# A change to a kernel

A Trainium2 kernel in raw Bass. Each change is traced through the code before it is run; then its result is given, and at the end why.

## The inputs

From the reference program:

~~~python
D_MODEL = 2048
BATCH = 1
SEQ = 256
DEPTH = 1
N_META = 16
RWKV_HEAD = 64
RWKV_HEADS = D_MODEL // RWKV_HEAD
RWKV_DIM = RWKV_HEADS * RWKV_HEAD
DECAY_LORA = 96
ICL_LORA = 96
GATE_LORA = 256
DECAY_SCALE = math.exp(-0.5)
GN_EPS = 64e-5
POOL_WINDOWS = (2, 4, 8, 16)
POOL_GROUPS = len(POOL_WINDOWS)
POOL_DIM = D_MODEL // 2
POOL_GROUP_DIM = POOL_DIM // POOL_GROUPS
N_BRANCHES = 2
RWKV_SPLITS = (RWKV_DIM, RWKV_DIM, RWKV_DIM, DECAY_LORA, ICL_LORA, GATE_LORA)
RWKV_COLS = sum(RWKV_SPLITS)
IN_COLS = RWKV_COLS + POOL_DIM + N_BRANCHES * D_MODEL
PEER_HEADS = 8
PEER_TOPK = 16
N_KEYS = 128
N_EXPERTS = N_KEYS * N_KEYS
PEER_KEY_DIM = 256
PEER_HALF = PEER_KEY_DIM // 2
PEER_BLOCK = 128
DN_ALPHA = (2.0 * DEPTH) ** 0.25
DN_BETA = (8.0 * DEPTH) ** -0.25
LN_EPS = 1e-5
kernel_name = 'hybrid_rwkv7_pool_peer_deepnorm'
_drawn_inputs = setup_inputs
def setup_inputs(seed: int = 0) -> dict:
    key = jax.random.key(seed)
    ks = iter(jax.random.split(key, 40))
    nrm = lambda shape, scale: jax.random.normal(next(ks), shape, jnp.float32) * scale
    uni = lambda shape, lo, hi: jax.random.uniform(next(ks), shape, jnp.float32, lo, hi)
    L, D = DEPTH, D_MODEL
    return {
        'x': nrm((BATCH, SEQ, D), 1.0),
        'meta_tokens': nrm((N_META, D), 1.0),
        'ln_in_g': 1.0 + nrm((D,), 0.05),
        'ln_in_b': nrm((D,), 0.05),
        'w_in': nrm((L, D, IN_COLS), D ** -0.5),
        'mu_shift': uni((L, RWKV_COLS), 0.0, 1.0),
        'w0': uni((L, RWKV_DIM), -4.0, 2.0),
        'w_w2': nrm((L, DECAY_LORA, RWKV_DIM), DECAY_LORA ** -0.5),
        'a0': nrm((L, RWKV_DIM), 0.5),
        'w_a2': nrm((L, ICL_LORA, RWKV_DIM), ICL_LORA ** -0.5),
        'w_g2': nrm((L, GATE_LORA, RWKV_DIM), GATE_LORA ** -0.5),
        'k_k': 0.85 + nrm((L, RWKV_DIM), 0.05),
        'k_a': 1.0 + nrm((L, RWKV_DIM), 0.05),
        'r_k': nrm((L, RWKV_HEADS, RWKV_HEAD), 0.1),
        'gn_g': 1.0 + nrm((L, RWKV_DIM), 0.05),
        'gn_b': nrm((L, RWKV_DIM), 0.05),
        'w_pool': nrm((L, POOL_GROUPS, POOL_GROUP_DIM, POOL_GROUP_DIM), POOL_GROUP_DIM ** -0.5),
        'pool_scale': 1.0 + nrm((L, POOL_DIM), 0.1),
        'b_gate': nrm((L, N_BRANCHES, D), 0.1),
        'w_branch_a': nrm((L, RWKV_DIM, D), RWKV_DIM ** -0.5),
        'w_branch_b': nrm((L, POOL_DIM, D), POOL_DIM ** -0.5),
        'w_out': nrm((L, D, D), DN_BETA * D ** -0.5),
        'ln1_g': 1.0 + nrm((L, D), 0.05),
        'ln1_b': nrm((L, D), 0.05),
        'w_q_peer': nrm((L, D, PEER_HEADS * PEER_KEY_DIM), D ** -0.5),
        'sub_keys': nrm((L, 2, N_KEYS, PEER_HALF), PEER_HALF ** -0.5),
        'u_table': nrm((L, N_EXPERTS, D), D ** -0.5),
        'v_table': nrm((L, N_EXPERTS, D), DN_BETA),
        'ln2_g': 1.0 + nrm((L, D), 0.05),
        'ln2_b': nrm((L, D), 0.05),
    }
def setup_inputs(seed=0):
    import zlib
    import numpy as np
    out = dict(_drawn_inputs(seed))
    spreads = {}
    factors = {}
    for name, (base, spread) in spreads.items():
        noise = np.random.default_rng([zlib.crc32(name.encode()), seed]).standard_normal(out[name].shape)
        drawn = base * np.exp(spread * noise) if base else spread * noise
        out[name] = __import__('jax').numpy.asarray(drawn.astype(out[name].dtype))
    for name, factor in factors.items():
        out[name] = (out[name] * factor).astype(out[name].dtype)
    return out
~~~

## The kernel

This version passes the check below. Parts that the changes do not touch are left out, as marked.

~~~python
import concourse.bass as bass
from concourse import mybir
from contextlib import ExitStack
import numpy as np
F32 = mybir.dt.float32
I32 = mybir.dt.int32
U32 = mybir.dt.uint32
F32R = mybir.dt.float32r
ALU = mybir.AluOpType
ACT = mybir.ActivationFunctionType
AX = mybir.AxisListType
P = 128
D = 2048
KT = D // P
META = 16
SEQ = 256
T = META + SEQ
TT = SEQ // P
HEAD = 64
PAIRS = D // P
CH = 64
NCH = 5
TP = NCH * CH
# ... lines 24 to 34 left out
HEADS = 8
TOPK = 16
N_KEYS = 128
ALPHA = 2.0 ** 0.25
LEVELS = 6
C_ID, C_ONES, C_SCAN, C_SU, C_IU, C_M1, C_IST = 0, 128, 256, 576, 640, 704, 768
# ... lines 41 to 62 left out
class Core:
    def __init__(self, nc, ctx):
        self.nc, self.ctx, self.sems = nc, ctx, []
    def sem(self, name):
        s = self.nc.alloc_semaphore(name)
        self.sems.append(s)
        return s
    def release_sems(self):
# ... lines 71 to 78 stand in the diff
    if not isinstance(value, int) or value > 0:
        eng.wait_ge(sem, value)
def leading_bits(nc, high, x):
    return nc.vector.tensor_copy(high.bitcast(F32R), x)
def rest_bits(eng, low, x, high):
    return eng.tensor_tensor(low.bitcast(F32R), x, high, ALU.subtract)
def split(nc, high, low, x):
    leading_bits(nc, high, x)
    nc.vector.drain()
# ... lines 88 to 91 left out
        mm = nc.tensor.matmul(out, a.bitcast(F32R), b.bitcast(F32R), start=start and n == 0, stop=stop and n == 2)
    return mm
def input_stage(k, w):
    nc = k.nc
    with ExitStack() as ctx:
        xm = k.sb("x_meta", [META, D], ctx=ctx)
        gam = k.sb("ln_in_gamma", [P, D], ctx=ctx)
        bet = k.sb("ln_in_beta", [P, D], ctx=ctx)
        raw = k.sb("raw_vectors", [P, 2, P], ctx=ctx)
        stats = k.sb("ln_stats", [P, 3, 4, 6], ctx=ctx)
        mv = k.sb("ln_mean_var", [P, 3, 2], ctx=ctx)
        rs = k.sb("ln_rstd", [P, 3, 2], ctx=ctx)
        tp = [k.ps(f"turn{i}", [P, 512], ctx) for i in range(4)]
        pv = k.ps("turn_vectors", [P, 256], ctx)
        s_zero, s_rest = k.sem("in_zero"), k.sem("in_rest")
        s_x0, s_const, s_x, s_raw = k.sem("in_x0"), k.sem("in_const"), k.sem("in_x"), k.sem("in_raw")
        s_gb, s_var, s_rstd, s_h = k.sem("in_gamma_beta"), k.sem("in_var"), k.sem("in_rstd"), k.sem("in_h")
        s_turn, s_out, s_pv = k.sem("in_turned"), k.sem("in_evacuated"), k.sem("in_vectors_turned")
        ident = k.const[:, C_ID:C_ID + P]
        tiles = [(xm[:, :], META, 0), (k.h[:, 0, :], P, META), (k.h[:, 1, :], P, META + P)]
        block = ctx.enter_context(nc.Block())
        @block.sync
        def _(sp):
            sp.dma_start(k.h[:, 0, :], w["x"][0, 0:P, :]).then_inc(s_x0, 16)
            sp.dma_start(k.h[:, 1, :], w["x"][0, P:SEQ, :]).then_inc(s_x, 16)
            sp.dma_start(xm[:], w["meta_tokens"]).then_inc(s_x, 16)
            sp.dma_start(gam[:], w["ln_in_g"].rearrange("(a d) -> a d", a=1).to_broadcast((P, D))).then_inc(s_gb, 16)
            sp.dma_start(bet[:], w["ln_in_b"].rearrange("(a d) -> a d", a=1).to_broadcast((P, D))).then_inc(s_gb, 16)
            sp.dma_start(k.const[:], w["consts"]).then_inc(s_const, 16)
            src = w["w_in"][0].rearrange("(k p) c -> p k c", p=P)
            for g in range(4):
                sp.dma_start(k.lora_raw[:, 4 * g:4 * g + 4, :], src[:, 4 * g:4 * g + 4, LORA0:POOL0]).then_inc(k.s_lora_w[g], 16)
        @block.gpsimd
        def _(pool):
# ... lines 126 to 129 left out
            rows = [mu] + [w[n][0].rearrange("(r c) -> r c", c=P) for n in ("w0", "a0", "k_k", "k_a")]
# ... lines 131 to 216 left out
        wh, wt = (k.sb(f"lora_weights{n}", [P, KT, POOL0 - LORA0], ctx=ctx) for n in ("_high", "_rest"))
        pp = [k.ps(f"lora_project{i}", [P, T], ctx) for i in range(len(k.lora_tiles))]
        s_w, s_split = k.s_lora_w, k.sem("lora_split")
        s_mm, s_own, s_mix = k.sem("lora_projected"), k.sem("lora_own"), k.sem("lora_mixed")
        block = ctx.enter_context(nc.Block())
        @block.tensor
        def _(pe):
            for g in range(4):
                pe.wait_ge(s_split, g + 1)
                for i, (c0, n) in enumerate(k.lora_tiles):
                    for kt in range(4 * g, 4 * g + 4):
                        mm = product(nc, pp[i][0:n, :], [x[:, kt, c0 - LORA0:c0 - LORA0 + n] for x in (wh, wt)],
                                     (k.hT_high[:, kt, :], k.hT[:, kt, :]), kt == 0, kt == KT - 1)
                    if g == 3:
                        mm.then_inc(s_mm, 1)
        @block.vector
        def _(dve):
            for g in range(4):
                dve.wait_ge(s_w[g], 16)
                split(nc, *(x[:, 4 * g:4 * g + 4, :] for x in (wh, wt, raw))).then_inc(s_split, 1)
            for i, (_, n) in enumerate(k.lora_tiles):
                dve.wait_ge(s_own, i + 1)
                nc.vector.scalar_tensor_tensor(out=k.lora[0:n, i, 1:T], in0=pp[i][0:n, 0:T - 1], scalar=k.mu_lora[0:n, i:i + 1],
                                               in1=k.lora[0:n, i, 1:T], op0=ALU.mult, op1=ALU.add).then_inc(s_mix, 1)
        @block.scalar
        def _(act):
            for i, (_, n) in enumerate(k.lora_tiles):
                act.wait_ge(s_mm, i + 1)
                nc.scalar.activation(k.lora[0:n, i, :], pp[i][0:n, :], ACT.Copy, scale=k.om_lora[0:n, i:i + 1]).then_inc(s_own, 1)
            for i, f in ((0, ACT.Tanh), (2, ACT.Sigmoid), (3, ACT.Sigmoid)):
                act.wait_ge(s_mix, i + 1)
                n = k.lora_tiles[i][1]
                nc.scalar.activation(k.lora[0:n, i, :], k.lora[0:n, i, :], f)
# ... lines 250 to 261 left out
def rwkv_stage(k, w):
    nc = k.nc
    with ExitStack() as ctx:
        sb = lambda name, shape: k.sb(name, shape, ctx=ctx)
        two = lambda name, shape: [sb(f"{name}{i}", shape) for i in range(2)]
        HK = KT // 2
        raw, wh, wt = ([sb(f"w_in{n}{i}", [P, HK, P]) for i in range(2)] for n in ("", "_high", "_rest"))
# ... lines 269 to 275 left out
        gate, bon = sb("gate", [P, SEQ]), sb("bonus", [P, SEQ])
# ... lines 277 to 298 left out
        ident = k.const[:, C_ID:C_ID + P]
# ... lines 300 to 310 left out
            def step(b, par, lo, hi):
                for name, i in ORDER:
                    if lo <= STAGE[name] <= hi and name in units:
                        units[name](i, b - STAGE[name], (par + STAGE[name]) % 2)
# ... lines 315 to 321 left out
        W = w["w_in"][0].rearrange("(k p) c -> p k c", p=P)
        Wg = w["w_g2"][0].rearrange("(j p) c -> p j c", p=P)
        block = ctx.enter_context(nc.Block())
        @block.sync
        def _(sp):
            def load(b, first=False):
                for u in range(6):
                    if u > 1 or not first:
                        wait(sp, q["split"], b * 6 + u - 1)
                    sp.dma_start(raw[u % 2][:], W[:, u % 2 * HK:u % 2 * HK + HK, bass.ds(b * P + u // 2 * D, P)]).then_inc(q[f"w_in{u % 2}"], 16)
                if not first:
                    wait(sp, q["lora_mm"], b * 3)
                for dst, src in ((ww2[:], w["w_w2"][0][:, bass.ds(b * P, P)]), (wa2[:], w["w_a2"][0][:, bass.ds(b * P, P)]),
                                 (wg2[:], Wg[:, :, bass.ds(b * P, P)])):
                    sp.dma_start(dst, src).then_inc(q["lora_w"], 16)
            load(0, True)
            with sp.Fori(1, PAIRS) as b:
                load(b)
# ... lines 340 to 348 left out
                pool.sem_inc(q["seen"], 1)
# ... lines 350 to 403 left out
                nc.tensor.matmul(low[:, 0:TP], ones, sq[:], start=True, stop=True).then_inc(q["norm"], 1)
# ... lines 405 to 495 left out
                nc.tensor.matmul(var_ps, ones, ysq[:], start=True, stop=True).then_inc(q["var"], 1)
# ... lines 497 to 640 left out
                n.tensor_tensor(xs[:], xs[:], mask(C_IST, NCH), ALU.add).then_inc(q["X"], 1)
# ... lines 642 to 670 left out
                    n.tensor_tensor(xs[:, c0:], xs[:, c0:], c3(inv[2][:, add]), ALU.add).then_inc(q["X"], 1)
# ... lines 672 to 714 left out
def norm_stats(nc, x, n, stats, mv, rs):
    for j in range(4):
        nc.vector.bn_stats(stats[0:n, j, :], x[:, 512 * j:512 * (j + 1)])
    return norm_variance(nc, n, stats, mv, rs)
# ... lines 719 to 739 left out
def row_broadcast(v):
    return v.rearrange("(a d) -> a d", a=1).to_broadcast((P, D))
def pool_stage(k, w):
# ... lines 743 to 745 left out
    with ExitStack() as ctx:
        HK = KT // 2
        raw = k.sb("pool_weights", [P, KT, gd], ctx=ctx)
        wh, wt = ([k.sb(f"pool_weights{n}{i}", [P, KT, gd], ctx=ctx) for i in range(2)] for n in ("_high", "_rest"))
# ... lines 750 to 755 left out
        s_w, s_wm = [k.sem("pool_w0"), k.sem("pool_w1")], k.sem("pool_wm")
        s_split, s_rest = k.sem("pool_split"), k.sem("pool_rest")
        s_u, s_uc, s_pd, s_m, s_y = k.sem("pool_u"), k.sem("pool_uc"), k.sem("pool_d"), k.sem("pool_m"), k.sem("pool_y")
        src = w["w_in"][0].rearrange("(k p) c -> p k c", p=P)
        block = ctx.enter_context(nc.Block())
        @block.sync
        def _(sp):
            for g in range(groups):
                for h in range(2):
                    wait(sp, s_split, 2 * (g - 1) + h + 1)
                    sp.dma_start(raw[:, h * HK:(h + 1) * HK], src[:, h * HK:(h + 1) * HK, POOL0 + g * gd:POOL0 + (g + 1) * gd]).then_inc(s_w[h], 16)
                if g == 0:
                    for h in range(groups):
                        sp.dma_start(wm[:, h, :, :], w["w_pool"][0, h].rearrange("(j p) d -> p j d", p=P)).then_inc(s_wm, 16)
# ... lines 770 to 844 left out
def merge_stage(k, w):
    nc = k.nc
    with ExitStack() as ctx:
        HK = KT // 2
        halves = [(n, h) for n, kts in enumerate((KT, KT, KT, KT // 2)) for h in range(kts // HK)]
        raw, wh, wt = ([k.sb(f"merge_w{n}{i}", [P, HK, P], ctx=ctx) for i in range(2)] for n in ("", "_high", "_rest"))
# ... lines 851 to 853 left out
        ps = [[k.ps(f"merge_ps{i}{n}", [P, 512], ctx) for n in range(4)] for i in range(2)]
        s_w, s_split, s_y = [k.sem(f"merge_w{i}") for i in range(2)], k.sem("merge_split"), k.sem("merge_y_split")
        s_half = k.sem("merge_half")
        s_gate = [k.sem(f"merge_gate{i}") for i in range(2)]
        s_load = k.sem("merge_load")
        s_bias, s_done = k.sem("merge_bias"), [k.sem(f"merge_done{i}") for i in range(2)]
        W = w["w_in"][0].rearrange("(k p) c -> p k c", p=P)
# ... lines 861 to 863 left out
        block = ctx.enter_context(nc.Block())
# ... lines 865 to 903 left out
        def _(act):
            def step(m, first=False):
                wait(act, s_bias, m + 1)
                for i in range(2):
                    for n in range(2):
                        wait(act, s_half, m * 14 + 7 * i + 2 * n + 2)
                        nc.scalar.activation(gt[i][:, n, :], ps[i][n][:, 0:SEQ], ACT.Sigmoid, bias=bias[:, 2 * n + i:2 * n + i + 1]).then_inc(s_gate[i], 1)
            step(0, True)
            with act.Fori(1, STEPS) as m:
                step(m)
# ... lines 914 to 922 left out
            def finish(m, i):
                wait(dve, s_gate[i], m * 2 + 2)
                g = gt[i]
                for n in range(2):
                    wait(dve, s_half, m * 14 + 7 * i + 6 + n)
                    nc.vector.tensor_tensor(g[:, n, :], g[:, n, :], ps[i][2 + n][:, 0:SEQ], ALU.mult)
                nc.vector.drain()
                nc.vector.tensor_tensor(g[:, 0, :], g[:, 0, :], g[:, 1, :], ALU.add)
# ... lines 931 to 960 left out
def out_stage(k, w):
    nc = k.nc
    NB = D // 512
    with ExitStack() as ctx:
        QK = KT // 4
        raw = k.out_raw
        wh, wt = ([k.sb(f"out_w{n}{i}", [P, QK, 512], ctx=ctx) for i in range(2)] for n in ("_high", "_rest"))
        gam, bet = (k.sb(f"ln1_{n}", [P, D], ctx=ctx)[:, :] for n in ("gamma", "beta"))
        stats, mv, rs = k.sb("ln1_stats", [P, TT, 4, 6], ctx=ctx), k.sb("ln1_mv", [P, TT, 2], ctx=ctx), k.sb("ln1_rs", [P, TT, 4], ctx=ctx)
        ps = [[k.ps(f"out_ps{i}{t}", [P, 512], ctx) for t in range(TT)] for i in range(2)]
        tp = [k.ps(f"out_turn{i}", [P, 512], ctx) for i in range(4)]
        s_w, s_gb = k.s_out_w, k.sem("out_gb")
        s_split, s_quarter = k.sem("out_split"), k.sem("out_quarter")
        s_mm = [k.sem("out_mm0"), k.sem("out_mm1")]
        s_ev = [k.sem("out_ev0"), k.sem("out_ev1")]
        s_var, s_rt, s_h, s_tp, s_tc = k.sem("ln1_var"), k.sem("ln1_root"), k.sem("ln1_h"), k.sem("ln1_turn"), k.sem("ln1_turned")
        W = w["w_out"][0].rearrange("(k p) c -> p k c", p=P)
        ident = k.const[:, C_ID:C_ID + P]
        block = ctx.enter_context(nc.Block())
# ... lines 980 to 993 left out
        def _(pe):
            def step(m, first=False):
                for i in range(2):
                    if not first:
                        wait(pe, s_ev[i], m * TT)
                    for q4 in range(4):
                        wait(pe, s_split, m * 8 + 4 * i + q4 + 1)
                        for t in range(TT):
                            for kh in range(QK):
                                kt = q4 * QK + kh
# ... lines 1004 to 1021 left out
        def _(dve):
            def parts(n, quarters):
                for q4 in quarters:
                    if q4 > 1:
                        dve.wait_ge(s_quarter, 3 * n + q4 - 1)
                    elif n:
                        (dve.wait_ge(s_mm[(n - 1) % 2], TT * ((n - 1) // 2 + 1)) if q4 else dve.wait_ge(s_quarter, 3 * n))
                    dve.wait_ge(s_w[q4 % 2], 32 * n + 16 * (q4 // 2) + 16)
                    split(nc, wh[q4 % 2][:], wt[q4 % 2][:], raw[q4 % 2][:]).then_inc(s_split, 1)
            parts(0, range(4))
            for n in range(NB):
                if n < NB - 1:
                    parts(n + 1, range(2))
                for t in range(TT):
                    dve.wait_ge(s_mm[n % 2], n // 2 * TT + t + 1)
                    x = k.h[:, t, n * 512:(n + 1) * 512]
                    nc.vector.scalar_tensor_tensor(out=x, in0=x, scalar=ALPHA, in1=ps[n % 2][t][:], op0=ALU.mult, op1=ALU.add).then_inc(s_ev[n % 2], 1)
                nc.vector.drain()
# ... lines 1040 to 1043 left out
            for t in range(TT):
                norm_variance(nc, P, stats[:, t], mv[:, t], rs[:, t]).then_inc(s_var, 1)
            dve.wait_ge(s_gb, 32)
            for t in range(TT):
                dve.wait_ge(s_rt, t + 1)
                norm_apply(nc, k.h[:, t, :], P, mv[:, t], rs[:, t], gam, bet).then_inc(s_h, 1)
        @block.scalar
        def _(act):
            for t in range(TT):
                act.wait_ge(s_var, t + 1)
                nc.scalar.activation(rs[:, t, 2:3], rs[:, t, 1:2], ACT.Sqrt).then_inc(s_rt, 1)
            for t in range(TT):
# ... lines 1056 to 1064 stand in the diff
        keys, kT = sb("keys", [P, 2, P]), sb("keysT", [P, 2, P])
        qT = [sb(f"queryT{i}", [P, SEQ]) for i in range(2)]
        sc, sc2 = sb("scores", [P, TT, 2, N_KEYS]), sb("scores_left", [P, TT, 2, N_KEYS])
        sv, si = sb("side_best", [P, TT, 2, TOPK]), sb("side_index", [P, TT, 2, TOPK], U32)
        sif = sb("side_index_f", [P, TT, 2, TOPK])
        cand, cand2 = sb("candidates", [P, TT, TOPK, TOPK]), sb("candidates_left", [P, TT, TOPK * TOPK])
        tv, ti = sb("top", [P, TT, TOPK]), sb("top_pos", [P, TT, TOPK], U32)
# ... lines 1072 to 1150 stand in the diff
                d()
                for o in where:
                    v.max_index(index(o)[:, 0:8], value(o)[:, 0:8], values(o))
                    ins = v.match_replace(left(o), value(o)[:, 0:8], values(o), NEG)
                d()
                for o in where:
                    v.max(value(o)[:, 8:16], left(o))
                d()
# ... lines 1159 to 1179 stand in the diff
                v.tensor_copy(pf[:], pij[:])
                d()
                for i in range(2):
                    v.tensor_tensor(hot[:, i], pf[:, i].rearrange("p t (n a) -> p (t n) a", a=1).to_broadcast((P, TT * TOPK, TOPK)),
                                    iota.rearrange("p (a n) -> p a n", a=1).to_broadcast((P, TT * TOPK, TOPK)), ALU.is_equal)
# ... lines 1185 to 1356 stand in the diff
        k = Core(nc, ctx)
        k.lora_tiles = ((LORA0, DECAY_LORA), (LORA0 + DECAY_LORA, ICL_LORA),
                        (POOL0 - GATE_LORA, P), (POOL0 - P, P))
        k.const = k.sb("constants", [P, NCONST])
        k.h = k.sb("h", [P, TT, D])
        k.vec = k.sb("vectors", [P, NVEC, PAIRS])
        k.pool_scale = k.sb("pool_scale_t", [P, POOL_DIM // P])
        k.mu_lora = k.sb("mu_lora", [P, 4])
        k.om_lora = k.sb("one_minus_mu_lora", [P, 4])
# ... lines 1366 to 1372 stand in the diff
            with ExitStack() as early:
                k.lora_raw = k.sb("lora_weights", [P, KT, POOL0 - LORA0], ctx=early)
                k.s_lora_w = [k.sem(f"lora_w{g}") for g in range(4)]
# ... lines 1376 to 1379 left out
            k.ybT = k.sb("ybT", [P, KT // 2, SEQ], ctx=front)
            k.ybT_high = k.sb("ybT_high", [P, KT // 2, SEQ], ctx=front)
            k.pool_tmp = k.sb("pool_tmp", [P, 2, T], ctx=front)
# ... lines 1383 to 1397 stand in the diff
def kernel(**inputs):
    import numpy as _np
    import concourse.bacc as _bacc
# ... lines 1401 to 1410 left out
~~~

## The check

Each version is built for the chip and then run in the instruction-level simulator with its race detector on. The run must end, and the outputs must be finite and agree with the reference within bounds. A version can fail by a data race, a semaphore race, a deadlock, NaN or inf, wrong values, a read of memory that it has not written, or a refusal by the build. The simulator fills memory that was never written with NaN and refuses most reads of bytes that still belong to an earlier tile.

## Change 1, to the kernel above

~~~diff
--- before.py
+++ after.py
@@ -71,8 +71,8 @@
         self.nc.clear_and_free_semaphores(self.sems)
         self.nc.all_engine_barrier()
         self.sems = []
-    def sb(self, name, shape, dt=F32, ctx=None):
-        return (ctx or self.ctx).enter_context(self.nc.sbuf_tensor(name, shape, dt))
+    def sb(self, name, shape, dt=F32, ctx=None, side="left"):
+        return (ctx or self.ctx).enter_context(self.nc.sbuf_tensor(name, shape, dt, side=side))
     def ps(self, name, shape, ctx):
         return ctx.enter_context(self.nc.psum_tensor(name, shape, F32))
 def wait(eng, sem, value):
@@ -1056,9 +1056,14 @@
                 for q4 in range(4):
                     act.wait_ge(s_tp, t * 4 + q4 + 1)
                     nc.scalar.copy(k.h1T[:, 4 * q4:4 * q4 + 4, t * P:(t + 1) * P], tp[q4][:].rearrange("p (j t) -> p j t", t=P)).then_inc(s_tc, 1)
-def router_stage(k, w):
+def route_peer_stage(k, w, out):
     nc = k.nc
     NEG = -3.0e38
+    RU, RV, RD, UNIT = 6, 4, 8, 4
+    SLOTS = TT * HEADS * TOPK
+    UNITS = SLOTS // UNIT
+    PER_HEAD = TOPK // UNIT
+    PER_TILE = UNITS // TT
     with ExitStack() as ctx:
         sb = lambda name, shape, dt=F32: k.sb(name, shape, dt, ctx=ctx)
         wt = [k.query_raw, [sb(f"query_w1{i}", [P, KT, P]) for i in range(2)]]
@@ -1072,79 +1077,174 @@
         pij, pf = sb("top_side_pos", [P, 2, TT, TOPK], U32), sb("top_side_pos_f", [P, 2, TT, TOPK])
         hot = sb("one_hot", [P, 2, TT * TOPK, TOPK])
         ef, ex = sb("expert_sides", [P, 2, TT, TOPK]), sb("expert_f", [P, TT, TOPK])
-        pq = [k.ps(f"query_ps{i}", [P, 512], ctx) for i in range(2)]
-        pk = [k.ps(f"score_ps{i}", [P, 512], ctx) for i in range(2)]
-        pt = k.ps("keys_turn", [P, 512], ctx)
-        names = ("key_in", "key_turn", "key", "q_mm", "q", "s_mm", "s", "scored", "seen")
-        s = {n: k.sem(f"route_{n}") for n in names}
-        s_w = [k.s_query_w, [k.sem(f"route_w1{i}") for i in range(2)]]
+        gsum, grec = sb("gate_sum", [P, HEADS, TT]), sb("gate_rsum", [P, HEADS, TT])
+        ur = [sb(f"up_rows{i}", [P, D]) for i in range(RU)]
+        vr = [sb(f"down_rows{i}", [P, D]) for i in range(RV)]
+        dg = [sb(f"diagonal{i}", [P, P]) for i in range(RD)]
+        dots, weights = sb("dots", [P, SLOTS]), sb("weights", [P, SLOTS])
+        aid = sb("alpha_identity", [P, P])
+        gam, bet = sb("ln2_gamma", [P, D]), sb("ln2_beta", [P, D])
+        y = sb("ln2_y", [P, D])
+        stats, mv, rs = sb("ln2_stats", [P, 4, 6]), sb("ln2_mv", [P, 2]), sb("ln2_rs", [P, 4])
+        acc0 = [k.ps(f"peer_sum{n}", [P, 512], ctx) for n in range(4)]
+        late = [k.ps(f"query_then_peer_sum{n}", [P, 512], ctx) for n in range(4)]
+        acc, pq, pk = (acc0, late), late[0:2], late[2:4]
+        pt = acc0[0]
+        s_wq = [k.s_query_w, [k.sem(f"route_w1{i}") for i in range(2)]]
+        s_key_in, s_key_turn, s_key = k.sem("route_key_in"), k.sem("route_key_turn"), k.sem("route_key")
+        s_qmm, s_q, s_smm, s_s = k.sem("route_q_mm"), k.sem("route_q"), k.sem("route_s_mm"), k.sem("route_s")
+        s_scored, s_idx, s_shift, s_exp, s_gate = k.sem("route_scored"), k.sem("route_idx"), k.sem("route_shift"), k.sem("route_exp"), k.sem("route_gate")
+        s_u = [k.sem(f"up_arrived{i}") for i in range(RU)]
+        s_v = [k.sem(f"down_arrived{i}") for i in range(RV)]
+        s_dot, s_gelu, s_weight, s_diag, s_added = k.sem("peer_dot"), k.sem("peer_gelu"), k.sem("peer_weight"), k.sem("peer_diag"), k.sem("peer_added")
+        s_aid, s_gb, s_var, s_root, s_norm, s_out = k.sem("peer_aid"), k.sem("peer_gb"), k.sem("peer_var"), k.sem("peer_root"), k.sem("peer_norm"), k.sem("peer_out")
         W = w["w_q_peer"][0].rearrange("(k p) c -> p k c", p=P)
         ident = k.const[:, C_ID:C_ID + P]
         iota = k.const[:, C_IOTA:C_IOTA + TOPK]
+        def place(n):
+            t, rest = divmod(n, HEADS * TOPK)
+            return t, rest // TOPK, rest % TOPK
         block = ctx.enter_context(nc.Block())
         @block.sync
         def _(sp):
-            sp.dma_start(keys[:], w["sub_keys"][0].rearrange("s k c -> k s c")).then_inc(s["key_in"], 16)
-            def load(m, first=False):
-                col = sp.snap(m * (4 * P)) if not first else 0
-                for j in range(2):
-                    for i in range(2):
-                        if first and j == 0:
-                            continue
-                        if not first:
-                            wait(sp, s["q_mm"], m * 4 - 3 + 2 * j + i)
-                        sp.dma_start(wt[j][i][:], W[:, :, bass.ds(col + (2 * j + i) * P, P)]).then_inc(s_w[j][i], 16)
-            load(0, True)
-            with sp.Fori(1, HEADS // 2) as m:
-                load(m)
+            sp.dma_start(keys[:], w["sub_keys"][0].rearrange("s k c -> k s c")).then_inc(s_key_in, 16)
+            for h in range(1, HEADS):
+                for i in range(2):
+                    if h > 1:
+                        sp.wait_ge(s_qmm, 2 * (h - 2) + i + 1)
+                    col = (2 * h + i) * P
+                    sp.dma_start(wt[h % 2][i][:], W[:, :, col:col + P]).then_inc(s_wq[h % 2][i], 16)
+            sp.dma_start(gam[:], row_broadcast(w["ln2_g"][0])).then_inc(s_gb, 16)
+            sp.dma_start(bet[:], row_broadcast(w["ln2_b"][0])).then_inc(s_gb, 16)
+            for t in range(TT):
+                for n in range(4):
+                    sp.wait_ge(s_norm, 4 * t + n + 1)
+                    sp.dma_start(out[0, t * P:(t + 1) * P, n * 512:(n + 1) * 512], y[:, n * 512:(n + 1) * 512]).then_inc(s_out, 16)
+            sp.wait_ge(s_out, 16 * 4 * TT)
+        @block.gpsimd
+        def _(pool):
+            for u in range(UNITS + 1):
+                for i in range(UNIT):
+                    if u < UNITS:
+                        n = UNIT * u + i
+                        t, h, j = place(n)
+                        if t == 0 and j == 0:
+                            pool.wait_ge(s_idx, h + 1)
+                        if n >= RU:
+                            pool.wait_ge(s_dot, n - RU + 1)
+                        pool.indirect_dma_start(ur[n % RU][:], None, w["u_table"][0],
+                                                bass.IndirectOffsetOnAxis(ap=k.idx[:, t, h, j:j + 1], axis=0)).then_inc(s_u[n % RU], 16)
+                    if u:
+                        n = UNIT * (u - 1) + i
+                        t, h, j = place(n)
+                        if n >= RV:
+                            pool.wait_ge(s_added, n - RV + 1)
+                        pool.indirect_dma_start(vr[n % RV][:], None, w["v_table"][0],
+                                                bass.IndirectOffsetOnAxis(ap=k.idx[:, t, h, j:j + 1], axis=0)).then_inc(s_v[n % RV], 16)
         @block.tensor
         def _(pe):
-            pe.wait_ge(s["key_in"], 16)
+            pe.wait_ge(s_key_in, 16)
             for i in range(2):
                 mm = nc.tensor.transpose(pt[:, i * P:(i + 1) * P], keys[:, i, :], ident)
-            mm.then_inc(s["key_turn"], 1)
-            pe.wait_ge(s["key"], 1)
-            def step(m, first=False):
-                for j in range(2):
-                    for i in range(2):
-                        wait(pe, s_w[j][i], m * 16 + 16)
-                        if not (first and j == 0):
-                            wait(pe, s["q"], m * 4 + 2 * j - 1 + i)
-                        for kt in range(KT):
-                            mm = nc.tensor.matmul(pq[i][:, 0:SEQ], wt[j][i][:, kt, :], k.h1T[:, kt, :], start=(kt == 0), stop=(kt == KT - 1))
-                        mm.then_inc(s["q_mm"], 1)
-                    for i in range(2):
-                        wait(pe, s["q"], m * 4 + 2 * j + i + 1)
-                        if not (first and j == 0):
-                            wait(pe, s["s"], m * 4 + 2 * j - 1 + i)
-                        for t in range(TT):
-                            mm = nc.tensor.matmul(pk[i][:, t * P:(t + 1) * P], qT[i][:, t * P:(t + 1) * P], kT[:, i, :], start=True, stop=True)
-                        mm.then_inc(s["s_mm"], 1)
-            step(0, True)
-            with pe.Fori(1, HEADS // 2) as m:
-                step(m)
+            mm.then_inc(s_key_turn, 1)
+            def query(h):
+                for i in range(2):
+                    pe.wait_ge(s_wq[h % 2][i], 16 * (h // 2) + 16)
+                    if h:
+                        pe.wait_ge(s_q, 2 * (h - 1) + i + 1)
+                    for kt in range(KT):
+                        mm = nc.tensor.matmul(pq[i][:, 0:SEQ], wt[h % 2][i][:, kt, :], k.h1T[:, kt, :], start=(kt == 0), stop=(kt == KT - 1))
+                    mm.then_inc(s_qmm, 1)
+            def score(h):
+                for i in range(2):
+                    pe.wait_ge(s_q, 2 * h + i + 1)
+                    if h:
+                        pe.wait_ge(s_s, 2 * (h - 1) + i + 1)
+                    for t in range(TT):
+                        mm = nc.tensor.matmul(pk[i][:, t * P:(t + 1) * P], qT[i][:, t * P:(t + 1) * P], kT[:, i, :], start=True, stop=True)
+                    mm.then_inc(s_smm, 1)
+            def begin(t):
+                for n in range(4):
+                    nc.tensor.matmul(acc[t][n][:], aid[:], k.h[:, t, n * 512:(n + 1) * 512], start=True, stop=False, skip_group_check=True)
+            query(0)
+            pe.wait_ge(s_key, 1)
+            score(0)
+            pe.wait_ge(s_aid, 1)
+            begin(0)
+            query(1)
+            score(1)
+            for u in range(UNITS):
+                if u == PER_TILE:
+                    pe.wait_ge(s_q, 2 * HEADS)
+                    pe.wait_ge(s_s, 2 * HEADS)
+                    begin(1)
+                for i in range(UNIT):
+                    n = UNIT * u + i
+                    t = n // (HEADS * TOPK)
+                    pe.wait_ge(s_v[n % RV], 16 * (n // RV) + 16)
+                    pe.wait_ge(s_diag, n + 1)
+                    for c in range(4):
+                        mm = nc.tensor.matmul(acc[t][c][:], dg[n % RD][:], vr[n % RV][:, c * 512:(c + 1) * 512], start=False,
+                                              stop=(n % (HEADS * TOPK) == HEADS * TOPK - 1), skip_group_check=True)
+                    mm.then_inc(s_added, 1)
+                g, r = divmod(u, PER_HEAD)
+                if g + 2 < HEADS:
+                    if r == 0:
+                        query(g + 2)
+                    if r == 1:
+                        score(g + 2)
         @block.scalar
         def _(act):
-            act.wait_ge(s["key_turn"], 1)
-            nc.scalar.copy(kT[:], pt[:, 0:2 * P].rearrange("p (s c) -> p s c", s=2)).then_inc(s["key"], 1)
-            def step(m, first=False):
-                for j in range(2):
-                    for i in range(2):
-                        wait(act, s["q_mm"], m * 4 + 2 * j + i + 1)
-                        if not (first and j == 0):
-                            wait(act, s["s_mm"], m * 4 + 2 * j + i - 1)
-                        nc.scalar.copy(qT[i][:], pq[i][:, 0:SEQ]).then_inc(s["q"], 1)
-                    for i in range(2):
-                        wait(act, s["s_mm"], m * 4 + 2 * j + i + 1)
-                        if not (first and j == 0):
-                            wait(act, s["scored"], m * 2 + j)
-                        nc.scalar.copy(sc[:, :, i, :], pk[i][:, 0:TT * P].rearrange("p (t k) -> p t k", t=TT)).then_inc(s["s"], 1)
-            step(0, True)
-            with act.Fori(1, HEADS // 2) as m:
-                step(m)
+            act.wait_ge(s_key_turn, 1)
+            nc.scalar.copy(kT[:], pt[:, 0:2 * P].rearrange("p (s c) -> p s c", s=2)).then_inc(s_key, 1)
+            def query(h):
+                for i in range(2):
+                    act.wait_ge(s_qmm, 2 * h + i + 1)
+                    if h:
+                        act.wait_ge(s_smm, 2 * (h - 1) + i + 1)
+                    nc.scalar.copy(qT[i][:], pq[i][:, 0:SEQ]).then_inc(s_q, 1)
+            def score(h):
+                for i in range(2):
+                    act.wait_ge(s_smm, 2 * h + i + 1)
+                    if h:
+                        act.wait_ge(s_scored, h)
+                    nc.scalar.copy(sc[:, :, i, :], pk[i][:, 0:TT * P].rearrange("p (t k) -> p t k", t=TT)).then_inc(s_s, 1)
+            def exps(h):
+                act.wait_ge(s_shift, h + 1)
+                nc.scalar.activation(k.gates[:, :, h, :], k.gates[:, :, h, :], ACT.Exp).then_inc(s_exp, 1)
+            def root(t):
+                act.wait_ge(s_var, t + 1)
+                nc.scalar.activation(rs[:, 2:3], rs[:, 1:2], ACT.Sqrt).then_inc(s_root, 1)
+            query(0)
+            score(0)
+            exps(0)
+            query(1)
+            score(1)
+            for u in range(UNITS):
+                g, r = divmod(u, PER_HEAD)
+                if r == 1 and g + 1 < HEADS:
+                    exps(g + 1)
+                act.wait_ge(s_dot, UNIT * u + UNIT)
+                x = dots[:, UNIT * u:UNIT * (u + 1)]
+                nc.scalar.activation(x, x, ACT.Gelu).then_inc(s_gelu, 1)
+                if u == PER_TILE + 2:
+                    root(0)
+                act.wait_ge(s_weight, u + 1)
+                for i in range(UNIT):
+                    n = UNIT * u + i
+                    if n >= RD:
+                        act.wait_ge(s_added, n - RD + 1)
+                    nc.scalar.activation(dg[n % RD][:], ident, ACT.Copy, scale=weights[:, n:n + 1]).then_inc(s_diag, 1)
+                if g + 2 < HEADS:
+                    if r == 1:
+                        query(g + 2)
+                    if r == 2:
+                        score(g + 2)
+            root(1)
         @block.vector
         def _(dve):
             v, d = nc.vector, nc.vector.drain
+            v.tensor_scalar(aid[:], ident, ALPHA, None, ALU.mult).then_inc(s_aid, 1)
             def best16(value, index, values, left, where):
                 for o in where:
                     v.max(value(o)[:, 0:8], values(o))
@@ -1159,21 +1259,20 @@
                 for o in where:
                     v.max_index(index(o)[:, 8:16], value(o)[:, 8:16], left(o))
                 return ins
-            def step(m, j):
-                wait(dve, s["s"], m * 4 + 2 * j + 2)
-                dve.sem_inc(s["seen"], 1)
+            def route(h):
+                dve.wait_ge(s_s, 2 * h + 2)
                 sides = [(t, i) for t in range(TT) for i in range(2)]
                 best16(lambda o: sv[:, o[0], o[1], :], lambda o: si[:, o[0], o[1], :], lambda o: sc[:, o[0], o[1], :],
                        lambda o: sc2[:, o[0], o[1], :], sides)
                 d()
-                v.tensor_copy(sif[:], si[:]).then_inc(s["scored"], 1)
+                v.tensor_copy(sif[:], si[:]).then_inc(s_scored, 1)
                 for t in range(TT):
                     v.tensor_tensor(cand[:, t], sv[:, t, 0, :].rearrange("p (a b) -> p a b", b=1).to_broadcast((P, TOPK, TOPK)),
                                     sv[:, t, 1, :].rearrange("p (a b) -> p a b", a=1).to_broadcast((P, TOPK, TOPK)), ALU.add)
                 d()
                 best16(lambda t: tv[:, t], lambda t: ti[:, t], lambda t: cand[:, t].rearrange("p a b -> p (a b)"), lambda t: cand2[:, t], range(TT))
                 d()
-                v.tensor_copy(k.gates[:, :, bass.ds(m * 2 + j, 1), :].rearrange("p t a n -> p t (a n)"), tv[:])
+                v.tensor_tensor(k.gates[:, :, h, :], tv[:], tv[:, :, 0:1].to_broadcast((P, TT, TOPK)), ALU.subtract).then_inc(s_shift, 1)
                 v.tensor_scalar(pij[:, 0], ti[:], 4, None, ALU.logical_shift_right)
                 v.tensor_scalar(pij[:, 1], ti[:], 15, None, ALU.bitwise_and)
                 d()
@@ -1185,172 +1284,73 @@
                 d()
                 for i in range(2):
                     for t in range(TT):
-                        h = hot[:, i, t * TOPK:(t + 1) * TOPK, :]
-                        v.tensor_tensor(h, h, sif[:, t, i, :].rearrange("p (a n) -> p a n", a=1).to_broadcast((P, TOPK, TOPK)), ALU.mult)
+                        x = hot[:, i, t * TOPK:(t + 1) * TOPK, :]
+                        v.tensor_tensor(x, x, sif[:, t, i, :].rearrange("p (a n) -> p a n", a=1).to_broadcast((P, TOPK, TOPK)), ALU.mult)
                 d()
                 v.tensor_reduce(ef[:].rearrange("p i t n -> p (i t n)"), hot[:].rearrange("p i n c -> p (i n) c"), AX.X, ALU.add)
                 d()
                 v.scalar_tensor_tensor(out=ex[:], in0=ef[:, 0], scalar=float(N_KEYS), in1=ef[:, 1], op0=ALU.mult, op1=ALU.add)
                 d()
-                v.tensor_copy(k.idx[:, :, bass.ds(m * 2 + j, 1), :].rearrange("p t a n -> p t (a n)"), ex[:])
-                d()
-            def steps(m):
-                for j in range(2):
-                    step(m, j)
-            steps(0)
-            with dve.Fori(1, HEADS // 2) as m:
-                steps(m)
-def peer_stage(k, w, out):
-    nc = k.nc
-    GROUPS = TT * HEADS
-    RU, RV, RD = 4, 4, 4
-    with ExitStack() as ctx:
-        sb = lambda name, shape, dt=F32: k.sb(name, shape, dt, ctx=ctx)
-        ur = [sb(f"up_rows{i}", [P, D]) for i in range(RU)]
-        vr = [sb(f"down_rows{i}", [P, D]) for i in range(RV)]
-        dg = [sb(f"diagonal{i}", [P, P]) for i in range(RD)]
-        iu = [sb(f"up_experts{i}", [P, TOPK], I32) for i in range(2)]
-        iv = [sb(f"down_experts{i}", [P, TOPK], I32) for i in range(2)]
-        gat = [sb(f"group_gates{i}", [P, TOPK]) for i in range(2)]
-        dots = [sb(f"dots{i}", [P, TOPK]) for i in range(2)]
-        act_ = [sb(f"weights{i}", [P, TOPK]) for i in range(2)]
-        aid = sb("alpha_identity", [P, P])
-        gam, bet = sb("ln2_gamma", [P, D]), sb("ln2_beta", [P, D])
-        y = sb("ln2_y", [P, D])
-        mx, ss = sb("gate_sum", [P, TT, HEADS]), sb("gate_rsum", [P, TT, HEADS])
-        stats, mv, rs = sb("ln2_stats", [P, 4, 6]), sb("ln2_mv", [P, 2]), sb("ln2_rs", [P, 4])
-        ps = [[k.ps(f"peer_ps{t}{n}", [P, 512], ctx) for n in range(4)] for t in range(TT)]
-        s_u = [k.sem(f"up_arrived{i}") for i in range(RU)]
-        s_v = [k.sem(f"down_arrived{i}") for i in range(RV)]
-        names = ("gather", "idx_u", "idx_v", "dot", "gelu", "weight", "diag", "added", "aid", "gb", "y", "var", "root", "norm", "out", "gate", "exp", "shift")
-        s = {n: k.sem(f"peer_{n}") for n in names}
-        ident = k.const[:, C_ID:C_ID + P]
-        block = ctx.enter_context(nc.Block())
-        def schedule(eng, step):
-            step(0, 0, 0, None)
-            step(1, 1, 0, 0)
-            with eng.Fori(1, HEADS // 2) as m:
-                step(m * 2, 0, 0, 0)
-                step(m * 2 + 1, 1, 0, 0)
-            step(8, 0, 1, 0)
-            with eng.Fori(0, 3) as m:
-                step(m * 2 + 9, 1, 1, 1)
-                step(m * 2 + 10, 0, 1, 1)
-            step(15, 1, 1, 1)
-            step(16, 0, None, 1)
-        @block.sync
-        def _(sp):
-            sp.dma_start(gam[:], row_broadcast(w["ln2_g"][0])).then_inc(s["gb"], 16)
-            sp.dma_start(bet[:], row_broadcast(w["ln2_b"][0])).then_inc(s["gb"], 16)
-            for t in range(TT):
-                sp.wait_ge(s["norm"], t + 1)
-                sp.dma_start(out[0, t * P:(t + 1) * P, :], y[:]).then_inc(s["out"], 16)
-            sp.wait_ge(s["out"], 16 * TT)
-        @block.gpsimd
-        def _(pool):
-            def gather(rows, table, ix, j, arrived):
-                pool.sem_inc(s["gather"], 1)
-                pool.indirect_dma_start(rows[:], None, table, bass.IndirectOffsetOnAxis(ap=ix[:, j:j + 1], axis=0)).then_inc(arrived, 16)
-            def step(g, par, tu, tv):
-                flat = k.idx[:].rearrange("p t h n -> p (t h) n")
-                if tu is not None:
-                    nc.gpsimd.tensor_copy(iu[par][:], flat[:, bass.ds(g, 1), :].rearrange("p a n -> p (a n)")).then_inc(s["idx_u"], 1)
-                if tv is not None:
-                    nc.gpsimd.tensor_copy(iv[par][:], flat[:, bass.ds(g - 1, 1), :].rearrange("p a n -> p (a n)")).then_inc(s["idx_v"], 1)
-                if tu is not None:
-                    wait(pool, s["idx_u"], g + 1)
-                if tv is not None:
-                    wait(pool, s["idx_v"], g)
-                for j in range(TOPK):
-                    if tu is not None:
-                        if not isinstance(g, int) or g * TOPK + j >= RU:
-                            wait(pool, s["dot"], g * TOPK + (j - RU + 1))
-                        gather(ur[j % RU], w["u_table"][0], iu[par], j, s_u[j % RU])
-                    if tv is not None:
-                        if not isinstance(g, int) or (g - 1) * TOPK + j >= RV:
-                            wait(pool, s["added"], (g - 1) * TOPK + (j - RV + 1))
-                        gather(vr[j % RV], w["v_table"][0], iv[par], j, s_v[j % RV])
-            schedule(pool, step)
-        @block.vector
-        def _(dve):
-            v, d = nc.vector, nc.vector.drain
-            v.tensor_scalar(aid[:], ident, ALPHA, None, ALU.mult).then_inc(s["aid"], 1)
+                v.tensor_copy(k.idx[:, :, h, :], ex[:]).then_inc(s_idx, 1)
+            def gate(h):
+                dve.wait_ge(s_exp, h + 1)
+                v.tensor_reduce(gsum[:, h, :], k.gates[:, :, h, :], AX.X, ALU.add)
+                d()
+                v.reciprocal(grec[:, h, :], gsum[:, h, :])
+                d()
+                v.tensor_tensor(k.gates[:, :, h, :], k.gates[:, :, h, :],
+                                grec[:, h, :].rearrange("p (t a) -> p t a", a=1).to_broadcast((P, TT, TOPK)), ALU.mult).then_inc(s_gate, 1)
+            def dot(n):
+                dve.wait_ge(s_u[n % RU], 16 * (n // RU) + 16)
+                v.tensor_tensor_reduce(ur[n % RU][:], ur[n % RU][:], k.h[:, n // (HEADS * TOPK), :], 1.0, 0.0, ALU.mult, ALU.add,
+                                       dots[:, n:n + 1]).then_inc(s_dot, 1)
+            def weigh(u):
+                t, h, j = place(UNIT * u)
+                dve.wait_ge(s_gelu, u + 1)
+                dve.wait_ge(s_gate, h + 1)
+                v.tensor_tensor(weights[:, UNIT * u:UNIT * (u + 1)], dots[:, UNIT * u:UNIT * (u + 1)], k.gates[:, t, h, j:j + UNIT],
+                                ALU.mult).then_inc(s_weight, 1)
             def finish(t):
+                dve.wait_ge(s_added, HEADS * TOPK * (t + 1))
                 if t:
-                    dve.wait_ge(s["out"], 16 * t)
+                    dve.wait_ge(s_out, 16 * 4 * t)
                 for n in range(4):
-                    v.tensor_copy(y[:, n * 512:(n + 1) * 512], ps[t][n][:])
-                d()
-                norm_stats(nc, y[:, :], P, stats, mv, rs).then_inc(s["var"], 1)
-                dve.wait_ge(s["root"], t + 1)
-                norm_apply(nc, y[:, :], P, mv, rs, gam, bet).then_inc(s["norm"], 1)
-            def step(g, par, tu, tv):
-                if tu is not None:
-                    if not isinstance(g, int) or g >= 2:
-                        wait(dve, s["diag"], (g - 1) * TOPK)
-                    x = k.gates[:].rearrange("p t h n -> p (t h) n")[:, bass.ds(g, 1), :].rearrange("p a n -> p (a n)")
-                    v.tensor_copy(gat[par][:], x).then_inc(s["gate"], 1)
-                    for j in range(TOPK):
-                        wait(dve, s_u[j % RU], g * (16 * TOPK // RU) + 16 * (j // RU + 1))
-                        v.tensor_tensor_reduce(ur[j % RU][:], ur[j % RU][:], k.h[:, tu, :], 1.0, 0.0, ALU.mult, ALU.add,
-                                               dots[par][:, j:j + 1]).then_inc(s["dot"], 1)
-                    wait(dve, s["gelu"], g + 1)
-                    v.tensor_tensor(act_[par][:], dots[par][:], gat[par][:], ALU.mult).then_inc(s["weight"], 1)
-                if isinstance(g, int) and g in (HEADS, GROUPS):
-                    wait(dve, s["added"], g * TOPK)
-                    if g == HEADS:
-                        dve.wait_ge(s["gb"], 32)
-                    finish(g // HEADS - 1)
-            g = k.gates[:].rearrange("p t h n -> p (t h) n")
-            flat = lambda x: x[:].rearrange("p t h -> p (t h)")
-            v.tensor_copy(flat(mx), g[:, :, 0])
-            d()
-            wide = lambda x: x[:].rearrange("p t (h n) -> p (t h) n", n=1).to_broadcast((P, TT * HEADS, TOPK))
-            v.tensor_tensor(g, g, wide(mx), ALU.subtract).then_inc(s["shift"], 1)
-            dve.wait_ge(s["exp"], 1)
-            v.tensor_reduce(flat(mx), g, AX.X, ALU.add)
-            d()
-            v.reciprocal(flat(ss), flat(mx))
-            d()
-            v.tensor_tensor(g, g, wide(ss), ALU.mult)
-            d()
-            schedule(dve, step)
-        @block.scalar
-        def _(act):
-            def step(g, par, tu, tv):
-                if tv is not None:
-                    wait(act, s["weight"], g)
-                    for j in range(TOPK):
-                        if not isinstance(g, int) or (g - 1) * TOPK + j >= RD:
-                            wait(act, s["added"], (g - 1) * TOPK + (j - RD + 1))
-                        nc.scalar.activation(dg[j % RD][:], ident, ACT.Copy, scale=act_[1 - par][:, j:j + 1]).then_inc(s["diag"], 1)
-                if tu is not None:
-                    wait(act, s["dot"], g * TOPK + TOPK)
-                    nc.scalar.activation(dots[par][:], dots[par][:], ACT.Gelu).then_inc(s["gelu"], 1)
-                if isinstance(g, int) and g in (HEADS, GROUPS):
-                    act.wait_ge(s["var"], g // HEADS)
-                    nc.scalar.activation(rs[:, 2:3], rs[:, 1:2], ACT.Sqrt).then_inc(s["root"], 1)
-            act.wait_ge(s["shift"], 1)
-            nc.scalar.activation(k.gates[:], k.gates[:], ACT.Exp).then_inc(s["exp"], 1)
-            schedule(act, step)
-        @block.tensor
-        def _(pe):
-            pe.wait_ge(s["aid"], 1)
-            for t in range(TT):
+                    v.tensor_copy(y[:, n * 512:(n + 1) * 512], acc[t][n][:])
+                d()
+                norm_stats(nc, y[:, :], P, stats, mv, rs).then_inc(s_var, 1)
+                dve.wait_ge(s_root, t + 1)
+                dve.wait_ge(s_gb, 32)
+                scale, p = rs[:, 2:3], rs[:, 3:4]
+                v.tensor_scalar(p, scale, scale, rs[:, 0:1], ALU.mult, ALU.mult)
+                d()
+                v.tensor_scalar(p, p, -0.5, 1.5, ALU.mult, ALU.add)
+                d()
+                v.tensor_tensor(scale, scale, p, ALU.mult)
+                d()
                 for n in range(4):
-                    nc.tensor.matmul(ps[t][n][:], aid[:], k.h[:, t, n * 512:(n + 1) * 512], start=True, stop=False, skip_group_check=True)
-            def step(g, par, tu, tv):
-                if tv is None:
-                    return
-                last = isinstance(g, int) and g in (HEADS, GROUPS)
-                for j in range(TOPK):
-                    wait(pe, s_v[j % RV], (g - 1) * (16 * TOPK // RV) + 16 * (j // RV + 1))
-                    wait(pe, s["diag"], (g - 1) * TOPK + j + 1)
-                    for n in range(4):
-                        mm = nc.tensor.matmul(ps[tv][n][:], dg[j % RD][:], vr[j % RV][:, n * 512:(n + 1) * 512], start=False,
-                                              stop=(last and j == TOPK - 1), skip_group_check=True)
-                    mm.then_inc(s["added"], 1)
-            schedule(pe, step)
+                    c = slice(n * 512, (n + 1) * 512)
+                    v.tensor_scalar(y[:, c], y[:, c], mv[:, 0:1], scale, ALU.subtract, ALU.mult)
+                    d()
+                    v.tensor_tensor(y[:, c], y[:, c], gam[:, c], ALU.mult)
+                    d()
+                    v.tensor_tensor(y[:, c], y[:, c], bet[:, c], ALU.add).then_inc(s_norm, 1)
+            route(0)
+            gate(0)
+            for u in range(UNITS):
+                g, r = divmod(u, PER_HEAD)
+                for i in range(UNIT):
+                    dot(UNIT * u + i)
+                    if i == 0 and u:
+                        weigh(u - 1)
+                if g + 1 < HEADS:
+                    if r == 0:
+                        route(g + 1)
+                    if r == 1:
+                        gate(g + 1)
+                if u == PER_TILE + 2:
+                    finish(0)
+            weigh(UNITS - 1)
+            finish(1)
 def program(nc, w, out):
     ctx = ExitStack()
     with ctx:
@@ -1366,7 +1366,7 @@
         k.idx = k.sb("experts", [P, TT, HEADS, TOPK], I32)
         k.gates = k.sb("gates", [P, TT, HEADS, TOPK])
         with ExitStack() as front:
-            k.yaT = k.sb("yaT", [P, KT, SEQ], ctx=front)
+            k.yaT = k.sb("yaT", [P, KT, SEQ], side="right")
             k.hT = k.sb("hT", [P, KT, T], ctx=front)
             k.hT_high = k.sb("hT_high", [P, KT, T], ctx=front)
             k.lora = k.sb("lora", [P, 4, T], ctx=front)
@@ -1383,15 +1383,14 @@
             pool_stage(k, w)
             k.mT = k.sb("mergedT", [P, KT, SEQ], ctx=front)
             k.mT_high = k.sb("mergedT_high", [P, KT, SEQ], ctx=front)
-            k.out_raw = [k.sb(f"out_w{i}", [P, 4, 512], ctx=front) for i in range(2)]
+            k.out_raw = [k.sb(f"out_w{i}", [P, 4, 512], side="right") for i in range(2)]
             k.s_out_w = [k.sem(f"out_w{i}") for i in range(2)]
             k.query_raw = [x[:].rearrange("p a (b c) -> p (a b) c", c=P) for x in k.out_raw]
             k.s_query_w = [k.sem(f"query_w{i}") for i in range(2)]
             merge_stage(k, w)
             k.h1T = k.yaT
             out_stage(k, w)
-            router_stage(k, w)
-        peer_stage(k, w, out)
+        route_peer_stage(k, w, out)
 _INS = ["x", "meta_tokens", "ln_in_g", "ln_in_b", "w_in", "mu_shift", "w0", "w_w2", "a0", "w_a2", "w_g2", "k_k", "k_a", "r_k",
         "gn_g", "gn_b", "w_pool", "pool_scale", "b_gate", "w_branch_a", "w_branch_b", "w_out", "ln1_g", "ln1_b", "w_q_peer",
         "sub_keys", "u_table", "v_table", "ln2_g", "ln2_b"]
~~~

### Trace

1. Hunks in order.
- `sb` gains `side="left"`, handed to `sbuf_tensor`.
- `router_stage` becomes `route_peer_stage(k, w, out)` with RU=6, RV=4, RD=8, UNIT=4, hence SLOTS=256, UNITS=64, PER_HEAD=4, PER_TILE=32.
- New buffers there include `ur`, `vr`, `dg`, `dots`, `weights`, `aid`, `gam`, `bet`, `y`, `gsum`, `grec`. PSUM: `acc0` (4) and `late` (4). `pq`/`pk` are `late`, `pt` is `acc0[0]`.
- Every engine program is rewritten as a static unroll. `peer_stage` and its index, gate and weight copies go.
- `yaT` and `out_raw` move to the right side under the outer context. The merged stage runs after `front` closes.

2. Space in the merged stage. In bytes: `query_w1` 16384, `keys`/`kT`/`qT` 4096, `sc`/`sc2` 4096, side bests 768, candidates 4096, top and positions 768, `hot` 4096, `ef`/`ex` 384, sums 128, `ur` 49152, `vr` 32768, `dg` 4096, `dots`/`weights` 2048, `aid` 512, `gam`/`bet`/`y` 24576, stats 120. Sum 148088. Resident: `h` 16384, `yaT` 16384, `out_raw` 16384, `idx`/`gates` 2048, so 199288. The Trainium skill's SBUF page leaves about 208 KiB, so about 13,500 remain for `const`, `vec` and the small vectors. NCONST and NVEC are left out. The last printed mask offset is 768, so constants near 1100 columns cost about 4.4 KB. Likely to fit. Earlier stages keep the same totals, since the moved buffers were live there already.

3. PSUM: 4 + 4 tiles of 2 KiB is exactly 8 banks. Can `begin(0)` overwrite `pt`? PE passes `pe.wait_ge(s_key, 1)` first, and `s_key` follows the ACT copy of `pt`. Can `begin(1)` hit `late` during a query? The last query and score are `g + 2 = 7`, at u=20 and 21. At u=32 PE waits `s_q` 16 and `s_s` 16, the final copies. Each accumulator bank gets one full-width `start=True`, then `start=False`, with no other start in that bank, so the has_written bits hold.

4. Who owns the bytes of `h1T` and `query_raw` once `front` closes? Both are in the right-side buffers held by `self.ctx`, so left tensors of the merged stage do not cover them. A prefetch of query weights still in flight therefore lands in owned bytes. Its issuing lines are left out but unchanged, and the old router consumed head 0 from it under `s_w[0][i]` at 16. The new `query(0)` waits for 16 as well.

5. Query weights: h=1 loads `wt[1]` unwaited, into fresh bytes. h=2 waits `s_qmm` at 1, 2; h=7 waits 11, 12, the query of h=5. PE waits `16 * (h // 2) + 16`: h=1 16, h=2 32, h=7 64. `pq[i]` is rewritten after `s_q` 2(h-1)+i+1, `qT[i]` after `s_smm` 2(h-1)+i+1, `pk[i]` after the same `s_s`, `sc` after `s_scored` h. All close.

6. Row rings. `ur`: slot n=6 waits `s_dot` 1, n=255 waits 250, that is dot 249, the previous user of slot 3. DVE waits `16 * (n // RU) + 16`: n=6 32. `vr`: n=4 waits `s_added` 1; PE waits 32 for it. `dg`: n=8 waits `s_added` 1. PE increments on the fourth matmul, and the TensorE page states matmuls complete in program order, so the increment covers all four reads. One semaphore per slot with one DMA in flight meets the DMA page's rule.

7. Indices and gates. Is `k.idx` read before it is written? At t=0, j=0 Pool waits `s_idx` h+1, and `route(h)` writes both tiles. For t=1 all eight have already been waited on. The writes of later heads touch other columns. Gates: `route` writes shifted values and increments `s_shift`; ACT takes Exp and increments `s_exp`; `gate` waits, reduces, drains, inverts, drains, multiplies and increments `s_gate`; `weigh` waits `s_gate` h+1. The Vector page warns that a same-engine read after write needs a semaphore or intervening op. Here a drain or a wait stands in every such place, also before `tv` is read.

8. Deadlock, start. DVE `route(0)` needs `s_s` 2, from ACT `score(0)`, behind PE `query(0)`, `score(0)`. ACT `exps(0)` needs `s_shift` 1, then `score(1)` needs `s_scored` 1, already met by `route(0)`. DVE `gate(0)` needs `s_exp` 1. Pool issues u rows 0-3, then 4, v0, 5, v1, 6 (dot 0). DVE: dots 0-3, `route(1)` (needs `s_s` 4, from ACT's prologue), dot 4, `weigh(0)` needing `s_gelu` 1. No cycle.

9. Deadlock, middle, g=2, u=8. DVE `route(3)` needs `s_s` 8, which ACT makes at u=6 after its diagonals. PE's `score(3)` at u=5 waits for ACT's `query(3)` at u=5, which waits for PE's `query(3)` at u=4. ACT's diagonals at u=6 (n=24..27) need `s_added` 17..20, unit 4, which PE finished before that query. At u=9 ACT does `exps(3)` first: `s_shift` 4 comes from DVE unit 8. ACT reaches u=9 after `s_weight` 9, given by `weigh(8)` early in DVE unit 9, before `gate(3)` asks for `s_exp` 4. Pool at u=9, i=3 wants dot 33 done (`s_dot` 34), and its preceding v34-4=v30 wanted unit 6 only. `weigh(7)` follows `dot(32)`, whose gather precedes every v of unit 7. Closed.

10. Tile change. At DVE u=34, dots to 139 and `weigh(33)` are issued before `finish(0)`, which waits `s_added` 128 (unit 31). ACT at u=34 does Gelu on `s_dot` 140, then `root(0)`, then waits `s_weight` 35. `root(0)` needs `s_var` 1, given inside `finish(0)`; no cycle. At the end `weigh(63)` precedes `finish(1)`, and `root(1)` comes after the last diagonals.

11. Output. `finish(1)` overwrites `y` after `s_out` 64, all four stores of tile 0; the tile 1 stores need `s_norm` 5 and cannot add earlier. Is a chunk stored incomplete? `s_norm` is on the bias add, and later chunks write other columns. Newton: p = scale²·`rs[:,0:1]`, then 1.5-0.5p, drained between steps. What `rs[:,0]` holds is set in `norm_variance`, left out; the formula needs variance plus epsilon there.

12. Legality: Pool touches no PSUM. DVE reads one PSUM input in the copies to `y`. ACT scale operands are [P,1]. Semaphore count is 35 new against 37 removed. The static gathers number 512, as before.

13. Weighing: no fault is established. The riskiest new access is the reuse of `late` by `begin(1)`, closed by `pe.wait_ge(s_s, 2 * HEADS)`. Residual risk lies in unseen constant sizes, `side` handling and the unseen meaning of `rs[:, 0:1]`. The forecast is a pass.

Verdict before the run: it passes the check (chance of passing: 84 in 100).

### Result

The version passed the check. It also gave the right result on a Trainium2 chip.

## Why change 1 passed

A near version deadlocked:

~~~text
DeadlockException: Deadlock detected!
simulate(): machine quiescent with 21 timeline(s) still parked — deadlock:
  Core 0: ACT waits for DVE, DVE waits for ACT.
  The program has branches, so an instruction said to be still to come may never run.
  Core 0: ACT is stuck at I-12213 (EventSemaphore, just before kernel.py:1235): peer_weight (Sem163) is 34 and must be >= 35. DVE I-13521 (TensorTensor, kernel.py:1311) would add 1, but comes 30 instructions after I-13490, where DVE is stuck; 29 more instructions would add to it.
[cut]
~~~

From that version to this one:

~~~diff
--- before.py
+++ after.py
@@ -1228,4 +1228,6 @@
                 x = dots[:, UNIT * u:UNIT * (u + 1)]
                 nc.scalar.activation(x, x, ACT.Gelu).then_inc(s_gelu, 1)
+                if u == PER_TILE + 2:
+                    root(0)
                 act.wait_ge(s_weight, u + 1)
                 for i in range(UNIT):
@@ -1239,6 +1241,4 @@
                     if r == 2:
                         score(g + 2)
-                if u == PER_TILE + 2:
-                    root(0)
             root(1)
         @block.vector
~~~

The place that could most easily have broken is the first tile's normalisation inside the unit loop. On DVE, unit 34 (`u == PER_TILE + 2`) issues dots 136 to 139 and `weigh(33)`, then `finish(0)`, which gives `s_var` and stops at `dve.wait_ge(s_root, t + 1)`. `weigh(34)` comes only in unit 35, behind it. So ACT must issue `root(0)` before it asks for `s_weight` 35.

In this version it does. In unit 34 ACT waits for `s_dot` 140, runs Gelu, calls `root(0)`, and only then reaches `act.wait_ge(s_weight, u + 1)`. `s_dot` 140 comes from dots placed before `finish(0)`.

The near version called `root(0)` at the end of the unit, after that wait and the diagonals. Its message shows exactly this: `peer_weight` is 34 and must be 35. DVE's next increment, I-13521, lies 30 instructions past I-13490, where DVE is stuck. The message names no semaphore for I-13490, but the code makes it likely `s_root`.

The rule comes from the code: each engine's program meets its waits in order, so the increment that another engine waits for must stand ahead of any wait of this engine whose own increment comes behind that other engine's wait. The pass on the chip agrees.

The trace in hindsight. Step 10 decided it, placing `root(0)` before `s_weight` 35. Step 3's "with no other start in that bank" is false: each of `late[0:2]` takes 8 query starts and each of `late[2:4]` 16 score starts, all before `begin(1)`, and `acc0[0]` takes two transposes before `begin(0)`. Step 9's "wanted unit 6 only" is false: row 30 is in unit 7 (28 to 31). Step 12's "512, as before" is false for static gathers: the old looped code traced 256 and executed 512. Steps 2, 4 and 11 rested partly on left-out lines: constant sizes, the prefetch, `norm_variance`. The pass settles the doubts on space, `side` and `rs[:, 0:1]`.

To carry over. When statically unrolled engine programs exchange a result mid-loop, such as a square root between DVE and ACT, write out both engines' order in that one unit and check that the reply is issued before any wait whose increment sits behind the other engine's wait for it.
